# A change to a kernel

A Trainium2 kernel in raw Bass. Each change is traced through the code before it is run; then its result is given, and at the end why.

## The inputs

From the reference program:

~~~python
D_MODEL = 2048
BATCH = 1
SEQ = 256
DEPTH = 1
MLA_HEADS = 16
MLA_Q_RANK = 512
MLA_KV_RANK = 256
MLA_NOPE_DIM = 128
MLA_ROPE_DIM = 64
MLA_V_DIM = 128
ROPE_THETA = 10000.0
SWA_Q_HEADS = 32
SWA_KV_HEADS = 4
SWA_HEAD_DIM = 64
SWA_GROUP = SWA_Q_HEADS // SWA_KV_HEADS
WINDOW = 128
BLOCK = 128
REL_BUCKETS = 32
REL_MAX_DIST = 128
D_FF = 5632
CONV_WIDTH = 3
N_BRANCHES = 2
EPS = 1e-6
MLA_WIDTH = MLA_HEADS * MLA_V_DIM
SWA_WIDTH = SWA_Q_HEADS * SWA_HEAD_DIM
SWA_KV_WIDTH = SWA_KV_HEADS * SWA_HEAD_DIM
IN_SPLITS = (MLA_Q_RANK, MLA_KV_RANK, MLA_ROPE_DIM, SWA_WIDTH, SWA_KV_WIDTH, SWA_KV_WIDTH, N_BRANCHES * D_MODEL)
IN_COLS = MLA_Q_RANK + MLA_KV_RANK + MLA_ROPE_DIM + SWA_WIDTH + 2 * SWA_KV_WIDTH + N_BRANCHES * D_MODEL
HEAD_DIM = 128
GRID_W = 64
Q_BLOCK = 128
A_Q_HEADS = 8
A_KV_HEADS = 2
A_GROUP = A_Q_HEADS // A_KV_HEADS
B_HEADS = 8
WIN_ROWS_MAX = 8
WIN_COLS = 16
A_WIDTH = A_Q_HEADS * HEAD_DIM
B_WIDTH = B_HEADS * HEAD_DIM
D_FF_2 = 4 * D_MODEL
def setup_inputs(seed=0):
    out = dict(first_inputs(seed))
    for name, value in second_inputs(seed + 1).items():
        if name != "x":
            out[name + "_2"] = value
    return out
def setup_inputs(seed=0):
    import zlib
    import numpy as np
    out = dict(_drawn_inputs(seed))
    spreads = {}
    factors = {'ffn_conv_b': 8.0,
     'q_norm_2': 8.0,
     'k_norm_2': 8.0,
     'pre_ple_norm_2': 7.006,
     'post_ple_norm_2': 2.73,
     'rel_pos_bias_2': 6.293}
    for name, (base, spread) in spreads.items():
        noise = np.random.default_rng([zlib.crc32(name.encode()), seed]).standard_normal(out[name].shape)
        drawn = base * np.exp(spread * noise) if base else spread * noise
        out[name] = __import__('jax').numpy.asarray(drawn.astype(out[name].dtype))
    for name, factor in factors.items():
        out[name] = (out[name] * factor).astype(out[name].dtype)
    return out
~~~

## The kernel

This version passes the check below. Parts that the changes do not touch are left out, as marked.

~~~python
import math
from contextlib import ExitStack
import numpy as np
import concourse.bass as bass
from concourse import mybir
F32 = mybir.dt.float32
F32R = mybir.dt.float32r
ALU = mybir.AluOpType
ACT = mybir.ActivationFunctionType
AX_X = mybir.AxisListType.X
P = 128
SEQ = 256
TB = SEQ // P
D = 2048
KT = D // P
# ... lines 16 to 18 left out
H1A, H1B = 32, FF1 // P - 32
H2A = FF2 // P // 2
MLA_HEADS = 16
SWA_HEADS = 32
# ... lines 23 to 25 left out
COLS = 512
UNIT = 2048
# ... lines 28 to 33 left out
HEAD_SCALE = 1.0 / math.sqrt(128)
BAND = 3 * P
# ... lines 36 to 43 stand in the diff
_u = 0
for _n, (_c, _) in STAGES.items():
    UNIT0[_n] = _u
    _u += _c
UNITS = _u
# ... lines 49 to 59 stand in the diff
               ("dn2a", 4), ("dn2b", 4), ("proj", 4), ("gate", 4)):
    CHUNKS[_n] = _c
# ... lines 62 to 72 left out
N_SWA, N_MLA, N_A2, N_B2 = SWA_HEADS // 2, MLA_HEADS // 2, 4, 4
def attention_jobs(block):
# ... lines 75 to 80 stand in the diff
    units, group = STAGES[name]
    turns = units // group
    if turns > 1:
        with engine.Fori(0, turns) as i:
            for k in range(group):
                body(i, k)
    else:
        for k in range(units):
            body(0, k)
class Steps:
    def __init__(self, engine, sem):
        self.engine, self.sem, self.n, self.i, self.per, self.at = engine, sem, 0, 0, 0, 0
    def loop(self, i, per):
        self.i, self.per, self.at = i, per, 0
# ... lines 95 to 105 left out
def program(nc, stream, x, consts, params, post_gains, bucket_table, bucket_hot, rpb, p_t, out):
    with ExitStack() as ctx:
        base = (nc.sbuf_base + 63) // 64 * 64
        KB = 1024
        def at(name, kb, shape, dtype=F32):
            return nc.alloc_sbuf_tensor_at(name, shape, dtype, offset=base + int(kb * KB))
        def sem(name):
            return ctx.enter_context(nc.semaphore(name))
# ... lines 114 to 116 left out
        xt_hi = at("xt_hi", 64, [P, KT, SEQ], F32R)
        xt_lo = at("xt_lo", 80, [P, KT, SEQ], F32R)
        qs = at("qs", 96, [P, 16, TB, P])
        qn = at("qn", 112, [P, 16, TB, P])
# ... lines 121 to 131 left out
        pr1 = at("pr1", 174, [P, 3, 2, BAND])
# ... lines 133 to 140 stand in the diff
        res = at("res", 112, [P, TB, D])
        hid_hi = at("hid_hi", 128, [P, 32, SEQ], F32R)
        hid_lo = at("hid_lo", 160, [P, 32, SEQ], F32R)
        v2 = at("v2", 128, [P, TB, 1280])
        ka2 = at("ka2", 138, [P, 2, SEQ])
# ... lines 146 to 152 stand in the diff
        hn_a = at("hn_a", 177, [P, SEQ])
        hn_b = at("hn_b", 178, [P, SEQ])
        pr2 = at("pr2", 96, [P, 3, 2, 2, SEQ])
        pt2 = at("pt2", 180, [P, 2, 2, 2, SEQ])
# ... lines 157 to 164 left out
        squares_hid = at("squares_hid", 154, [P, TB, COLS])
        yg_xt = at("yg_xt", 64, [P, TB, D])
        yg_hid = at("yg_hid", 128, [P, TB, D])
        yg_gate = at("yg_gate", 160, [P, TB, D])
        gain_xt = at("gain_xt", 84, [P, D])
        gain_hid = at("gain_hid", 176, [P, D])
        conv = at("conv", 203.5, [P, SEQ])
# ... lines 172 to 178 stand in the diff
        sw_bias = at("sw_bias", 199.5, [P, 2, 2, SEQ])
# ... lines 180 to 182 left out
        ps = ctx.enter_context(nc.psum_tensor("ps", [P, 8, COLS], F32))
        band_dram = nc.dram_tensor("band_bias", (SWA_HEADS, BAND), F32, kind="Internal").ap()
# ... lines 185 to 202 left out
        hi_ready, lo_ready, weights_used = sem("hi_ready"), sem("lo_ready"), sem("weights_used")
        t_act, t_dve, c_act, c_dve = sem("t_act"), sem("t_dve"), sem("c_act"), sem("c_dve")
# ... lines 205 to 207 left out
        added, squared, meaned, rstd_ready, normed = (
            sem(n) for n in ("added", "squared", "meaned", "rstd_ready", "normed"))
# ... lines 210 to 215 left out
        kr_moved, kr_ready, kr_copied, ks_copied = (
            sem(n) for n in ("kr_moved", "kr_ready", "kr_copied", "ks_copied"))
        qr_swapped, qr_ready = sem("qr_swapped"), sem("qr_ready")
        bias_in, bias_masked = [sem("bias_in0"), sem("bias_in1")], sem("bias_masked")
        scored, minus_max, exp_done, denom_ready, p_normed, p_turned = (
# ... lines 221 to 228 stand in the diff
        pe_in, pe_hi_ready, pe_lo_ready, sig_ready, e_ready = (
            sem(n) for n in ("pe_in", "pe_hi_ready", "pe_lo_ready", "sig_ready", "e_ready"))
        out_done, y_squared = sem("out_done"), sem("y_squared")
        def flat(ap):
            return ap.rearrange("p a b -> p (a b)")
        def halves(ap):
            return ap.rearrange("p (a t) -> p a t", t=P)
        block = ctx.enter_context(nc.Block())
# ... lines 237 to 258 left out
        def _(pe):
# ... lines 260 to 275 left out
            def all_tiles_read(name):
                _, a, d = TILES[name]
                pe.wait_ge(t_act, a) if a else None
                pe.wait_ge(t_dve, d) if d else None
            def chunks_read(n):
                if n > 0:
# ... lines 282 to 287 stand in the diff
                    for j in range(2):
                        s = half_at(name, i, k, j)
                        wh = w_hi[:, s, :].rearrange("p (c n) -> p c n", n=P)
                        wl = w_lo[:, s, :].rearrange("p (c n) -> p c n", n=P)
                        hi, lo = acts(k)
                        for c in range(8):
                            kt = 8 * j + c
                            if name in AFTER_NORM and k == 0 and kt % 2 == 0:
                                xt_ready(kt + 2)
                            dst = ps[:, (t0 + k) % 4, 0:SEQ]
# ... lines 298 to 305 stand in the diff
                    ch, g = k // per_chunk, k % per_chunk
                    if g == 0 and (ch >= 1 or not isinstance(i, int)):
                        step = group // per_chunk
                        n = c0 + ch - 1
                        pe.wait_ge(c_act, i * step + n)
# ... lines 311 to 313 left out
                    for j in range(2):
                        s = half_at(name, i, k, j)
                        for c in range(2):
# ... lines 317 to 320 left out
                            for tb in range(TB):
                                dst = ps[:, 4 + 2 * ((c0 + ch) % 2) + tb, :]
                                last = three(dst, (hi, lo), (w_hi, w_lo),
# ... lines 324 to 331 stand in the diff
                counts["norm"] += 1
                all_tiles_read(tiles)
# ... lines 334 to 348 left out
            all_tiles_read("qs")
            t_stage("qs", xt, lambda i, k: tile_free("qs", i, k))
# ... lines 351 to 396 left out
            def narrow(name, hi, lo, first_kt, chunks=range(4)):
                for ch in chunks:
# ... lines 399 to 405 left out
                                         (slice(None), s, slice(kt * COLS, (kt + 1) * COLS)), kt == 0, kt == 1)
# ... lines 407 to 413 stand in the diff
                def scores(n):
                    kind, j = jobs[n]
                    g = g0 + n
                    if n >= 2 and jobs[n - 2][0] == "a2":
                        pe.wait_ge(exp_done, g - 1)
# ... lines 419 to 425 stand in the diff
                            last = mm(bank[:, SEQ:BAND], qs[half, j, 0, :], ks[half, j // 4, 0:P],
# ... lines 427 to 440 left out
                def turn(n):
# ... lines 442 to 444 left out
                        pe.wait_ge(pt_act, g)
# ... lines 446 to 452 stand in the diff
                            pe.transpose(bank[:, P:SEQ], pr[:, 0:P], ident)
# ... lines 454 to 461 left out
                def values(n):
# ... lines 463 to 467 left out
                    if g >= 2:
                        pe.wait_ge(o_act, g - 1)
# ... lines 470 to 476 stand in the diff
                                dst = ps[64 * h:64 * h + 64, 6 + g % 2, 0:SEQ]
# ... lines 478 to 492 left out
                for n in range(len(jobs) + 2):
                    if n + 1 < len(jobs):
                        scores(n + 1)
                    if n >= 2:
# ... lines 497 to 521 stand in the diff
            def ffn(up, down, per_chunk, per_tile):
                all_tiles_read(up)
                if per_tile == 2:
                    def free(i, k):
                        if k >= 4 or not isinstance(i, int):
                            pe.wait_ge(t_dve, i * 4 + (TILES[up][2] + k - 3))
                else:
                    def free(i, k):
                        if k >= 4 or not isinstance(i, int):
                            pe.wait_ge(hid_product, i * 4 + (HID0[up] + k - 3))
# ... lines 532 to 564 left out
            all_tiles_read("qk2")
            for k in range(26):
# ... lines 567 to 573 left out
                for j in range(2):
# ... lines 575 to 581 left out
                    last.then_inc(weights_used, 1)
                if 1 <= k <= 10:
# ... lines 584 to 596 stand in the diff
            pe.wait_ge(pe_lo_ready, 1)
# ... lines 598 to 603 left out
        def _(act):
# ... lines 605 to 614 left out
            def ahead(name, i, k):
                h = 2 * (UNIT0[name] + k) + LEAD
                step = 2 * STAGES[name][1]
                split_hi(h, i, step)
                split_hi(h + 1, i, step)
            def used(name, i, k, j=1):
                act.wait_ge(weights_used, i * (2 * STAGES[name][1]) + (2 * (UNIT0[name] + k) + j + 1))
# ... lines 622 to 632 left out
            def turned_hi(banks):
# ... lines 634 to 636 left out
                for kt in range(KT):
                    act.wait_ge(turned, 8 * e + 4 + kt // 4 + 1)
# ... lines 639 to 649 stand in the diff
                        for tb in range(TB):
                            ins = activation(junk[:, tb, :], y[:, tb, bass.ds(i * (bound * COLS) + ch * COLS, COLS)],
                                             ACT.Square, scale=D ** -0.5,
                                             accum_out=stat[:, bass.ds(i * bound + (tb * 5 + ch), 1)])
                        ins.then_inc(c_act, 1)
                stage_loop(nc.scalar, name, body)
# ... lines 656 to 706 left out
            for k in range(2):
                ahead("kvv", 0, k)
                for j in range(2):
                    ch = 2 * k + j
# ... lines 711 to 717 stand in the diff
                def exponentials(n):
# ... lines 719 to 728 left out
                    for h in range(2):
                        for blk in range(TB):
                            bias = nm[:, 4 * r + 2 * h + blk:4 * r + 2 * h + blk + 1]
                            total = rs[:, 4 * r + 2 * h + blk:4 * r + 2 * h + blk + 1]
                            if blockno == 1:
                                dst = pr1[:, g % 3, h, 0:SEQ] if blk else pr1[:, g % 3, h, SEQ:BAND]
# ... lines 735 to 741 stand in the diff
                                src, scale = dst, 1.0
                            last = activation(dst, src, ACT.Exp, bias=bias, scale=scale, accum_out=total)
                    last.then_inc(exp_done, 1)
                def turned_out(n):
# ... lines 746 to 748 left out
                        act.wait_ge(pv_done, g - 1)
# ... lines 750 to 762 stand in the diff
                        activation(qn[:, 2 * j:2 * j + 2, :, :].rearrange("p h a t -> p (h a t)"), src, ACT.Copy
                                   ).then_inc(o_act, 1)
                    elif kind == "a2":
                        activation(flat(xt_hi[:, 2 * j:2 * j + 2, :]), src, ACT.Copy).then_inc(o_act, 1)
# ... lines 767 to 769 left out
                for n in range(len(jobs) + 2):
                    if n >= 2:
                        turned_out(n - 2)
                    if n < len(jobs):
# ... lines 774 to 797 stand in the diff
# ... lines 798 to 801 left out
                def body(i, k):
                    ahead(name, i, k)
                    if k % 2:
                        n = i * 2 + (HID0[name] + k // 2 + 1)
                        act.wait_ge(conved, n)
                        activation(act_tmp[:, :], conv[:, :], ACT.Gelu_apprx_tanh).then_inc(activated, 1)
                        act.wait_ge(hid_product, n)
                        activation(hid_hi[:, bass.ds(i * 2 + k // 2, 1), :].rearrange("p a t -> p (a t)"),
                                   hid_f[:, :], ACT.Copy).then_inc(hid_hi_ready, 1)
# ... lines 811 to 813 left out
                def body(i, k):
                    ahead(name, i, k)
                    used(name, i, k)
                    n = HID0[name] + k
                    act.wait_ge(hid_product, i * 4 + n)
                    act.wait_ge(hid_hi_ready, i * 4 + n)
                    activation(act_tmp[:, :], ps[:, (TILES[name][0] + k) % 4, 0:SEQ], ACT.Relu).then_inc(t_act, 1)
                    act.wait_ge(t_act, i * 4 + (TILES[name][1] + k + 1))
                    activation(hid_hi[:, bass.ds(i * 4 + k, 1), :].rearrange("p a t -> p (a t)"),
                               act_tmp[:, :], ACT.Square).then_inc(hid_hi_ready, 1)
# ... lines 824 to 826 left out
                def body(i, k):
                    ahead(name, i, k)
                    if k % per_chunk == per_chunk - 1:
                        used(name, i, k)
                        act.wait_ge(c_dve, i * (STAGES[name][1] // per_chunk) + (CHUNKS[name] + k // per_chunk + 1))
                        act.sem_inc(c_act, 1)
# ... lines 833 to 847 left out
            for k in range(26):
# ... lines 849 to 864 left out
                if 1 <= k <= 10:
# ... lines 866 to 869 left out
# ... lines 870 to 877 stand in the diff
            relu_ffn("up2a")
# ... lines 879 to 916 left out
        def _(dve):
# ... lines 918 to 926 left out
            def ahead(name, i, k):
                h = 2 * (UNIT0[name] + k) + LEAD
                stp = 2 * STAGES[name][1]
                split_lo(h, i, stp)
                split_lo(h + 1, i, stp)
            def used(name, i, k, j=1):
                dve.wait_ge(weights_used, i * (2 * STAGES[name][1]) + (2 * (UNIT0[name] + k) + j + 1))
# ... lines 934 to 1013 left out
                    nc.vector.tensor_copy(dst, halves(ps[:, (TILES["qs"][0] + k) % 4, 0:SEQ])[:, :, ::-1]).then_inc(t_dve, 1)
# ... lines 1015 to 1053 left out
            for k in range(2):
                ahead("kvv", 0, k)
                for j in range(2):
                    ch = 2 * k + j
# ... lines 1058 to 1064 stand in the diff
                def maxima(n):
# ... lines 1066 to 1068 left out
                    dve.wait_ge(scored, g + 1)
# ... lines 1070 to 1087 stand in the diff
                        step(nc.vector.tensor_reduce(mm_, pr, AX_X, ALU.max))
                        ts(m, mm_, -1.0, None, ALU.mult).then_inc(minus_max, 1)
# ... lines 1090 to 1137 left out
                def turned_out(n):
                    g = g0 + n
# ... lines 1140 to 1152 stand in the diff
                           ALU.subtract).then_inc(o_dve, 1)
                    else:
                        dve.wait_ge(o_act, g + 1)
# ... lines 1156 to 1159 left out
                for n in range(len(jobs) + 3):
# ... lines 1161 to 1164 left out
                    if blockno == 2 and n >= 3:
# ... lines 1166 to 1201 stand in the diff
                        b = 4 + 2 * ((c0 + ch) % 2)
                        cols = bass.ds(i * (chunks * COLS) + ch * COLS, COLS)
                        if add:
                            tt(y[:, :, cols], ps[:, b:b + 2, :], y[:, :, cols], ALU.add).then_inc(c_dve, 1)
# ... lines 1206 to 1249 left out
                def body(i, k):
                    ahead(name, i, k)
                    used(name, i, k)
                    n = HID0[name] + k + 1
                    dve.wait_ge(t_act, i * 4 + (TILES[name][1] + k + 1))
                    dve.wait_ge(hid_lo_ready, i * 4 + (n - 1))
                    stt(out=hid_f[:, :], in0=ps[:, (TILES[name][0] + k) % 4, 0:SEQ], scalar=0.0, in1=act_tmp[:, :],
                        op0=ALU.max, op1=ALU.mult).then_inc(hid_product, 1)
                    dve.wait_ge(hid_product, i * 4 + n)
                    dve.wait_ge(hid_hi_ready, i * 4 + n)
                    at_ = bass.ds(i * 4 + k, 1)
                    tt(hid_lo[:, at_, :].rearrange("p a t -> p (a t)"), hid_f[:, :],
                       hid_hi[:, at_, :].rearrange("p a t -> p (a t)").bitcast(F32), ALU.subtract
                       ).then_inc(hid_lo_ready, 1)
# ... lines 1264 to 1280 left out
            for k in range(26):
# ... lines 1282 to 1288 left out
                if 1 <= k <= 10:
# ... lines 1290 to 1297 left out
                    tt(hn_a[:, :], hn_a[:, :], hn_b[:, :], ALU.add)
# ... lines 1299 to 1306 stand in the diff
            relu_ffn("up2a")
            take("dn2a", H2A // 4)
            relu_ffn("up2b")
            dve.wait_ge(c_dve, CHUNKS["dn2b"])
# ... lines 1311 to 1342 left out
        def _(pool):
            dma = nc.gpsimd.dma_start
# ... lines 1345 to 1352 stand in the diff
            dma(hot[:, :], bucket_hot).then_inc(table_in, 16)
# ... lines 1354 to 1383 left out
            dma(res[:, :, :], x.rearrange("(t p) d -> p t d", p=P)).then_inc(res_in, 16)
            power()
            pre_powers()
# ... lines 1387 to 1411 stand in the diff
            power()
# ... lines 1413 to 1432 left out
    c0 = np.clip(col - 8, 0, 48)[:, None]
# ... lines 1434 to 1459 left out
def _stream(a):
    w = a["w_in"][0]
    cq, ckv, kr, q_s, k_s, v_s, g = np.split(w, np.cumsum([512, 256, 64, 2048, 256, 256]), axis=1)
# ... lines 1463 to 1469 stand in the diff
    pairs = np.stack([_t_units(up[:, :FF1]), _t_units(up[:, FF1:])], 1)
    down = a["ffn_w_down"][0]
    w2 = a["w_in_2"][0]
    qa, ka, va, qb, kb, vb = np.split(w2, np.cumsum([1024, 256, 256, 1024, 1024]), axis=1)
# ... lines 1474 to 1515 left out
~~~

## The check

Each version is built for the chip and then run in the instruction-level simulator with its race detector on. The run must end, and the outputs must be finite and agree with the reference within bounds. A version can fail by a data race, a semaphore race, a deadlock, NaN or inf, wrong values, a read of memory that it has not written, or a refusal by the build. The simulator fills memory that was never written with NaN and refuses most reads of bytes that still belong to an earlier tile.

## Change 1, to the kernel above

~~~diff
--- before.py
+++ after.py
@@ -36,8 +36,8 @@
 RPB_W = 31 + 2 * 48
 STAGES = {
     "cq": (8, 8), "k1": (3, 3), "qs": (16, 4), "qup": (6, 6), "kvk": (2, 2), "kvv": (2, 2),
-    "merge": (64, 4), "wout": (16, 8), "upA": (2 * H1A, 4), "dnA": (H1A, 16), "upB": (2 * H1B, 4),
-    "dnB": (H1B, H1B), "v2": (10, 10), "qk2": (26, 26), "wo2": (16, 8), "up2a": (H2A, 4),
+    "gate0": (2, 2), "merge": (56, 8), "mergeZ": (6, 6), "wout": (16, 8), "upA": (2 * H1A, 4), "dnA": (H1A, 16), "upB": (2 * H1B, 4),
+    "dnB": (H1B, H1B), "v2": (10, 10), "qk2": (26, 26), "wo2": (16, 16), "up2a": (H2A, 4),
     "dn2a": (H2A, 16), "up2b": (H2A, 4), "dn2b": (H2A, 16), "proj": (2, 2), "gate": (16, 16),
 }
 UNIT0 = {}
@@ -49,11 +49,18 @@
 TILES = {}
 _t = _a = _d = 0
 for _n, _c, _ca, _cd in (("k1", 3, 2, 1), ("qs", 16, 8, 8), ("qup", 24, 12, 12), ("kvk", 16, 8, 8),
-                         ("merge", 64, 32, 32), ("upA", 2 * H1A, 0, 2 * H1A), ("upB", 2 * H1B, 0, 2 * H1B),
+                         ("gate0", 2, 2, 0), ("merge", 56, 28, 28), ("mergeZ", 6, 2, 4), ("upA", 2 * H1A, 0, 2 * H1A), ("upB", 2 * H1B, 0, 2 * H1B),
                          ("qk2", 26, 18, 8), ("up2a", H2A, H2A, 0), ("up2b", H2A, H2A, 0)):
     TILES[_n] = (_t, _a, _d)
     _t, _a, _d = (_t + _c + 3) // 4 * 4, _a + _ca, _d + _cd
 TILES["end"] = (_t, _a, _d)
+MERGE = {
+    "gate0": [("gate", 0, 0), ("gate", 0, 1)],
+    "merge": [("gate", 1, 0), ("gate", 1, 1), ("out", 0, 1), ("out", 0, 0),
+              ("gate", 2, 0), ("gate", 2, 1), ("out", 1, 1), ("out", 1, 0)],
+    "mergeZ": [("gate", 1, 0), ("gate", 1, 1), ("out", 0, 1), ("out", 0, 0), ("out", 1, 1), ("out", 1, 0)],
+}
+MERGE_TILE0 = {"gate0": 0, "merge": 0, "mergeZ": 14}
 CHUNKS = {}
 _c = 0
 for _n, _k in (("cq", 2), ("kvv", 4), ("wout", 4), ("dnA", 4), ("dnB", 4), ("v2", 5), ("wo2", 4),
@@ -75,6 +82,9 @@
     if block == 1:
         return [("swa", j) for j in range(N_SWA)] + [("mla", j) for j in range(N_MLA)]
     return [("a2", j) for j in range(N_A2)] + [("b2", j) for j in range(N_B2)]
+def score_pair(block, g):
+    return 2 * (g % 2) if block == 1 else 6 - 2 * (g % 2)
+TURN_BANK, VALUE_BANK = {1: 4, 2: 0}, {1: 6, 2: 2}
 def score_reads(g):
     return g + 1 if g < N_SWA + N_MLA else g + 1 - N_A2
 def stage_loop(engine, name, body):
@@ -133,8 +143,8 @@
         pt1 = at("pt1", 183, [P, 2, 2, BAND])
         os_lo = at("os_lo", 96, [P, 16, SEQ], F32R)
         om_lo = at("om_lo", 112, [P, 16, SEQ], F32R)
-        om_hi = at("om_hi", 128, [P, 16, SEQ], F32R)
-        os_hi = at("os_hi", 144, [P, 16, SEQ], F32R)
+        os_hi = at("os_hi", 128, [P, 16, SEQ], F32R)
+        om_hi = at("om_hi", 144, [P, 16, SEQ], F32R)
         mg_hi = at("mg_hi", 160, [P, 16, SEQ], F32R)
         mg_lo = at("mg_lo", 176, [P, 16, SEQ], F32R)
         y = at("y", 96, [P, TB, D])
@@ -146,7 +156,7 @@
         qa2 = at("qa2", 140, [P, 8, TB, P])
         qb2 = at("qb2", 148, [P, 8, TB, P])
         kb2 = at("kb2", 156, [P, 8, SEQ])
-        nb_bias = at("nb_bias", 164, [P, 2, 2, 2, SEQ])
+        nb_bias = [at(f"nb_bias{j}", kb, [P, 2, 2, SEQ]) for j, kb in enumerate((164, 168, 188, 108))]
         hn_x = at("hn_x", 172, [P, 2, SEQ])
         hn_sq = at("hn_sq", 174, [P, 2, SEQ])
         hn_r = at("hn_r", 176, [P, SEQ])
@@ -172,7 +182,7 @@
         act_tmp = at("act_tmp", 204.5, [P, SEQ])
         hid_f = at("hid_f", 205.5, [P, SEQ])
         kr = at("kr", 203.5, [P, SEQ])
-        sg = at("sg", 203.5, [P, 2, SEQ])
+        sg = at("sg", 199.5, [P, 2, 2, SEQ])
         mg_f = at("mg_f", 205.5, [P, SEQ])
         rope_b = at("rope_b", 205.5, [P, SEQ])
         stat = at("stat", 206.5, [P, 104])
@@ -221,8 +231,9 @@
             sem(n) for n in ("scored", "minus_max", "exp_done", "denom_ready", "p_normed", "p_turned"))
         score_read, sink_exp = sem("score_read"), sem("sink_exp")
         pt_act, pt_dve, pv_done, o_act, o_dve = (sem(n) for n in ("pt_act", "pt_dve", "pv_done", "o_act", "o_dve"))
-        om_hi_ready, om_lo_ready, gate_sig, merged, mg_hi_ready, mg_lo_ready = (
-            sem(n) for n in ("om_hi_ready", "om_lo_ready", "gate_sig", "merged", "mg_hi_ready", "mg_lo_ready"))
+        os_hi_ready, os_lo_ready, om_hi_ready, om_lo_ready, merged, mg_hi_ready, mg_lo_ready = (
+            sem(n) for n in ("os_hi_ready", "os_lo_ready", "om_hi_ready", "om_lo_ready", "merged", "mg_hi_ready",
+                             "mg_lo_ready"))
         conved, activated, hid_product, hid_hi_ready, hid_lo_ready = (
             sem(n) for n in ("conved", "activated", "hid_product", "hid_hi_ready", "hid_lo_ready"))
         hn_scaled, hn_summed, hn_rooted, hn_done = (sem(n) for n in ("hn_scaled", "hn_summed", "hn_rooted", "hn_done"))
@@ -282,6 +293,8 @@
                     pe.wait_ge(c_act, n)
                     pe.wait_ge(c_dve, n)
             def t_stage(name, acts, free):
+                stage_loop(nc.tensor, name, t_body(name, acts, free))
+            def t_body(name, acts, free):
                 t0 = TILES[name][0]
                 def body(i, k):
                     free(i, k)
@@ -298,8 +311,11 @@
                             last = three(dst, (wh, wl), (hi, lo), (slice(None), c), (slice(None), kt),
                                          kt == 0, kt == KT - 1)
                         last.then_inc(weights_used, 1)
-                stage_loop(nc.tensor, name, body)
-            def n_stage(name, per_chunk, hi, lo, ready=None):
+                return body
+            def n_stage(name, per_chunk, hi, lo):
+                chunks_read(CHUNKS[name])
+                stage_loop(nc.tensor, name, n_body(name, per_chunk, hi, lo))
+            def n_body(name, per_chunk, hi, lo, ready=None):
                 c0 = CHUNKS[name]
                 group = STAGES[name][1]
                 def body(i, k):
@@ -324,8 +340,7 @@
                                              (slice(None), kt, slice(tb * P, (tb + 1) * P)), cols,
                                              kt == 0, kt == 4 * per_chunk - 1)
                         last.then_inc(weights_used, 1)
-                chunks_read(c0)
-                stage_loop(nc.tensor, name, body)
+                return body
             counts = {"norm": 0, "job": 0}
             def pre_norm(tiles, chunks, banks):
                 e = counts["norm"]
@@ -407,7 +422,7 @@
                     last.then_inc(weights_used, 1)
             pe.wait_ge(qr_ready, 8)
             narrow("kvv", ct_hi, ct_lo, 4)
-            def attend(blockno):
+            def attend(blockno, between):
                 jobs = attention_jobs(blockno)
                 g0 = counts["job"]
                 counts["job"] += len(jobs)
@@ -419,7 +434,7 @@
                     elif n >= 2:
                         pe.wait_ge(score_read, score_reads(g - 2))
                     for h in range(2):
-                        bank = ps[:, 2 * (g % 2) + h, :]
+                        bank = ps[:, score_pair(blockno, g) + h, :]
                         half = slice(64 * h, 64 * h + 64)
                         if kind == "swa":
                             mm(bank[:, 0:SEQ], qs[half, j, 1, :], ks[half, j // 4, :], start=True, stop=True)
@@ -446,7 +461,7 @@
                     if blockno == 2 and n >= 1:
                         pe.wait_ge(pt_dve, n)
                     for h in range(2):
-                        bank = ps[:, 4 + h, :]
+                        bank = ps[:, TURN_BANK[blockno] + h, :]
                         if blockno == 1:
                             pr = pr1[:, g % 3, h, :]
                             pe.transpose(bank[:, 0:P], pr[:, SEQ:BAND], ident)
@@ -470,7 +485,7 @@
                     if blockno == 2 and n >= 2:
                         pe.wait_ge(o_dve, n - 1)
                     for h in range(2):
-                        dst = ps[:, 6 + g % 2, h * SEQ:(h + 1) * SEQ]
+                        dst = ps[:, VALUE_BANK[blockno] + g % 2, h * SEQ:(h + 1) * SEQ]
                         if blockno == 1:
                             pt = pt1[:, g % 2, h, :]
                             if kind == "swa":
@@ -497,25 +512,37 @@
                         values(n - 2)
                     if 1 <= n <= len(jobs):
                         turn(n - 1)
-            all_tiles_read("merge")
+                    for work in between.get(n - len(jobs) + 1, ()):
+                        work()
+            def merge(name):
+                _, ta, td = TILES[name]
+                ahead_of = {kind: [sum(u[0] == kind for u in MERGE[name][:k]) for k in range(len(MERGE[name]))]
+                            for kind in ("gate", "out")}
+                operands = [(om_hi, om_lo), (os_hi, os_lo)]
+                def free(i, k):
+                    kind, _, branch = MERGE[name][k]
+                    if name == "gate0":
+                        pe.wait_ge(score_read, N_SWA + N_MLA - 1)
+                    elif kind == "gate":
+                        pe.wait_ge(t_act, i * 4 + (ta + ahead_of["gate"][k] - 1))
+                    else:
+                        if name == "mergeZ" and k >= 4:
+                            pe.wait_ge(t_act, ta + k - 3)
+                        elif td + ahead_of["out"][k] > 1 or not isinstance(i, int):
+                            n = td + ahead_of["out"][k] - 1
+                            pe.wait_ge(t_dve, i * 4 + n)
+                        pe.wait_ge(om_lo_ready if branch == 0 else os_lo_ready, 4)
+                return t_body(name, lambda k: (xt_hi, xt_lo) if MERGE[name][k][0] == "gate"
+                              else operands[MERGE[name][k][2]], free)
+            all_tiles_read("gate0")
             chunks_read(6)
             pe.wait_ge(kr_copied, 16)
             pe.wait_ge(ks_copied, 32)
-            attend(1)
+            gate0 = merge("gate0")
+            attend(1, {0: [lambda: gate0(0, 0)], 1: [lambda: gate0(0, 1)]})
             pe.wait_ge(score_read, N_SWA + N_MLA)
-            _, ta, td = TILES["merge"]
-            def merge_free(i, k):
-                if k == 0:
-                    pe.wait_ge(t_act, i * 2 + (ta - 1))
-                elif k == 1:
-                    pe.wait_ge(t_act, i * 2 + ta)
-                elif k == 2:
-                    pe.wait_ge(t_dve, i * 2 + (td - 1))
-                    pe.wait_ge(om_lo_ready, 8)
-                else:
-                    pe.wait_ge(t_dve, i * 2 + td)
-            operands = [(xt_hi, xt_lo), (xt_hi, xt_lo), (om_hi, om_lo), (os_hi, os_lo)]
-            t_stage("merge", lambda k: operands[k], merge_free)
+            for name in ("merge", "mergeZ"):
+                stage_loop(nc.tensor, name, merge(name))
             pe.wait_ge(o_act, N_SWA + N_MLA)
             pe.wait_ge(mg_lo_ready, 16)
             n_stage("wout", 4, mg_hi, mg_lo)
@@ -584,13 +611,19 @@
                     head_sums(k - 1)
             all_tiles_read("up2a")
             pe.wait_ge(hn_done, 10)
-            attend(2)
             jobs = N_SWA + N_MLA + N_A2 + N_B2
-            pe.wait_ge(o_act, jobs)
-            pe.wait_ge(o_dve, N_A2 + N_B2)
-            pe.wait_ge(score_read, score_reads(jobs - 1))
-            pe.wait_ge(exp_done, jobs)
-            n_stage("wo2", 4, xt_hi, xt_lo)
+            def heads_ready(i, k):
+                if k < 4:
+                    pe.wait_ge(o_act, N_SWA + N_MLA + 2 * k + 2)
+                    pe.wait_ge(o_dve, 2 * k + 2)
+                if k == 0:
+                    pe.wait_ge(score_read, score_reads(jobs - 2))
+                if k == 4:
+                    pe.wait_ge(score_read, score_reads(jobs - 1))
+            wo2 = n_body("wo2", 4, xt_hi, xt_lo, heads_ready)
+            attend(2, {0: [lambda: wo2(0, 0)], 1: [lambda: wo2(0, 1)]})
+            for k in range(2, STAGES["wo2"][0]):
+                wo2(0, k)
             pre_norm("up2a", CHUNKS["dn2a"], BANKS_T)
             ffn("up2a", "dn2a", H2A // 4, 1)
             ffn("up2b", "dn2b", H2A // 4, 1)
@@ -639,11 +672,12 @@
                     c = G_PRE + e * KT + kt
                     activation(xt_hi[:, kt, :], ps[:, banks[kt // 2], (kt % 2) * SEQ:(kt % 2 + 1) * SEQ], ACT.Copy,
                                scale=par[:, c:c + 1]).then_inc(xt_hi_ready, 1)
-            def chunk_squares(name, per_chunk, junk):
+            def chunk_squares(name, per_chunk, junk, begun=0):
                 c0 = CHUNKS[name]
                 bound = STAGES[name][1] // per_chunk
                 def body(i, k):
-                    ahead(name, i, k)
+                    if k >= begun:
+                        ahead(name, i, k)
                     if k % per_chunk == per_chunk - 1:
                         ch = k // per_chunk
                         act.wait_ge(c_dve, i * bound + (c0 + ch + 1))
@@ -711,7 +745,7 @@
                     used("kvv", 0, k, j)
                     activation(v1[:, 0, ch * COLS:(ch + 1) * COLS], ps[:, 4 + 2 * ((CHUNKS["kvv"] + ch) % 2), :],
                                ACT.Copy).then_inc(c_act, 1)
-            def attend(blockno):
+            def attend(blockno, between):
                 jobs = attention_jobs(blockno)
                 g0 = counts["job"]
                 counts["job"] += len(jobs)
@@ -735,7 +769,7 @@
                             else:
                                 dst = pr2[:, g % 3, h, blk, :]
                             if kind == "a2":
-                                src, scale = ps[:, 2 * r + h, blk * SEQ:(blk + 1) * SEQ], HEAD_SCALE
+                                src, scale = ps[:, score_pair(blockno, g) + h, blk * SEQ:(blk + 1) * SEQ], HEAD_SCALE
                                 if h == 0 and blk == 0:
                                     act.wait_ge(p_turned, g - 2)
                             else:
@@ -750,13 +784,13 @@
                     if blockno == 1:
                         activation(pt1[:, g % 2, :, :], ps[:, 4:6, 0:BAND], ACT.Copy).then_inc(pt_act, 1)
                     else:
-                        activation(pt2[:, g % 2, 0, :, :].rearrange("p a b -> p (a b)"), ps[:, 4, :], ACT.Copy
+                        activation(pt2[:, g % 2, 0, :, :].rearrange("p a b -> p (a b)"), ps[:, 0, :], ACT.Copy
                                    ).then_inc(pt_act, 1)
                 def outputs(n):
                     kind, j = jobs[n]
                     g = g0 + n
                     act.wait_ge(pv_done, g + 1)
-                    src = ps[:, 6 + g % 2, :]
+                    src = ps[:, VALUE_BANK[blockno] + g % 2, :]
                     if kind == "swa":
                         activation(qs[:, j, :, ::-1], halves(src[:, 0:SEQ]), ACT.Copy).then_inc(o_act, 1)
                     elif kind == "mla":
@@ -774,24 +808,42 @@
                         exponentials(n)
                     if n >= 2:
                         outputs(n - 2)
-            attend(1)
+                    for work in between.get(n - len(jobs) + 1, ()):
+                        work()
+            def outputs_hi(src, dst, q, done):
+                activation(flat(dst[:, 4 * q:4 * q + 4, :]),
+                           src[:, 4 * q:4 * q + 4, :, :].rearrange("p a b c -> p (a b c)"), ACT.Copy).then_inc(done, 1)
+            def os_hi_part(qq):
+                act.wait_ge(scored, N_SWA + N_MLA)
+                act.wait_ge(o_act, N_SWA)
+                for q in qq:
+                    outputs_hi(qs, os_hi, q, os_hi_ready)
+            def merge(name):
+                _, ta, td = TILES[name]
+                def body(i, k):
+                    ahead(name, i, k)
+                    kind, place, branch = MERGE[name][k]
+                    tile = MERGE_TILE0[name] + place
+                    if kind == "gate":
+                        used(name, i, k)
+                        if tile >= 2:
+                            act.wait_ge(merged, i * 2 + (tile - 1))
+                        activation(sg[:, place % 2, branch, :], ps[:, (TILES[name][0] + k) % 4, 0:SEQ], ACT.Sigmoid
+                                   ).then_inc(t_act, 1)
+                    elif branch == 0:
+                        act.wait_ge(merged, i * 2 + (tile + 1))
+                        dst = mg_hi[:, tile:tile + 1, :] if isinstance(i, int) else mg_hi[:, bass.ds(i * 2 + tile, 1), :]
+                        activation(dst.rearrange("p a t -> p (a t)"), mg_f[:, :], ACT.Copy).then_inc(mg_hi_ready, 1)
+                return body
+            gate0 = merge("gate0")
+            attend(1, {0: [lambda: os_hi_part((0, 1)), lambda: gate0(0, 0)],
+                       1: [lambda: os_hi_part((2, 3)), lambda: gate0(0, 1)]})
             act.wait_ge(o_act, N_SWA + N_MLA)
             act.wait_ge(pv_done, N_SWA + N_MLA)
             for q in range(4):
-                for src, dst in ((qn, om_hi), (qs, os_hi)):
-                    activation(flat(dst[:, 4 * q:4 * q + 4, :]),
-                               src[:, 4 * q:4 * q + 4, :, :].rearrange("p a b c -> p (a b c)"), ACT.Copy
-                               ).then_inc(om_hi_ready, 1)
-            def merge(i, k):
-                ahead("merge", i, k)
-                if k < 2:
-                    used("merge", i, k)
-                    activation(sg[:, k, :], ps[:, (TILES["merge"][0] + k) % 4, 0:SEQ], ACT.Sigmoid).then_inc(t_act, 1)
-                if k == 3:
-                    act.wait_ge(merged, i + 1)
-                    activation(mg_hi[:, bass.ds(i, 1), :].rearrange("p a t -> p (a t)"), mg_f[:, :], ACT.Copy
-                               ).then_inc(mg_hi_ready, 1)
-            stage_loop(nc.scalar, "merge", merge)
+                outputs_hi(qn, om_hi, q, om_hi_ready)
+            for name in ("merge", "mergeZ"):
+                stage_loop(nc.scalar, name, merge(name))
             chunk_squares("wout", 4, squares_hid)
             counts["post"] += 1
             row_squares()
@@ -870,8 +922,8 @@
                     activation(hn_r[:, :], ps[:, 4 + n % 4, 0:SEQ], ACT.Sqrt, scale=1.0 / P, bias=eps_col
                                ).then_inc(hn_rooted, 1)
             act.wait_ge(weights_used, 2 * UNIT0["wo2"])
-            attend(2)
-            chunk_squares("wo2", 4, squares_hid)
+            attend(2, {0: [lambda: ahead("wo2", 0, 0)], 1: [lambda: ahead("wo2", 0, 1)]})
+            chunk_squares("wo2", 4, squares_hid, begun=2)
             counts["post"] += 1
             row_squares()
             turned_hi(BANKS_T)
@@ -1058,7 +1110,7 @@
                     used("kvv", 0, k, j)
                     nc.vector.tensor_copy(v1[:, 1, ch * COLS:(ch + 1) * COLS],
                                           ps[:, 5 + 2 * ((CHUNKS["kvv"] + ch) % 2), :]).then_inc(c_dve, 1)
-            def attend(blockno):
+            def attend(blockno, between):
                 jobs = attention_jobs(blockno)
                 g0 = counts["job"]
                 counts["job"] += len(jobs)
@@ -1070,18 +1122,18 @@
                     m = nm[:, 4 * r:4 * r + 4]
                     if kind == "a2":
                         mm_ = mx[:, 6 * r:6 * r + 4]
-                        step(nc.vector.tensor_reduce(mm_, ps[:, 2 * r:2 * r + 2, :].rearrange("p h (b k) -> p h b k", k=SEQ),
+                        step(nc.vector.tensor_reduce(mm_, ps[:, score_pair(2, g):score_pair(2, g) + 2, :].rearrange("p h (b k) -> p h b k", k=SEQ),
                                                      AX_X, ALU.max))
                         ts(m, mm_, -HEAD_SCALE, None, ALU.mult).then_inc(minus_max, 1)
                         return
                     if g >= 3:
                         dve.wait_ge(p_turned, g - 2)
-                    banks = ps[:, 2 * r:2 * r + 2, :]
+                    banks = ps[:, score_pair(blockno, g):score_pair(blockno, g) + 2, :]
                     if kind == "b2":
                         dve.wait_ge(bias_masked, j + 1)
                         pr = pr2[:, g % 3, :, :, :].rearrange("p h b k -> p (h b) k")
                         stt(out=pr2[:, g % 3, :, :, :].rearrange("p h b k -> p h (b k)"), in0=banks, scalar=HEAD_SCALE,
-                            in1=nb_bias[:, j % 2, :, :, :].rearrange("p h b k -> p h (b k)"),
+                            in1=nb_bias[j].rearrange("p h b k -> p h (b k)"),
                             op0=ALU.mult, op1=ALU.add).then_inc(score_read, 1)
                         dve.wait_ge(score_read, score_reads(g))
                         mm_ = mx[:, 6 * r:6 * r + 4]
@@ -1140,13 +1192,13 @@
                     dve.wait_ge(p_turned, g + 1)
                     if g >= 2:
                         dve.wait_ge(pv_done, g - 1)
-                    nc.vector.tensor_copy(pt2[:, g % 2, 1, :, :].rearrange("p a b -> p (a b)"), ps[:, 5, :]
+                    nc.vector.tensor_copy(pt2[:, g % 2, 1, :, :].rearrange("p a b -> p (a b)"), ps[:, 1, :]
                                           ).then_inc(pt_dve, 1)
                 def outputs(n):
                     kind, j = jobs[n]
                     g = g0 + n
                     dve.wait_ge(pv_done, g + 1)
-                    src = ps[:, 6 + g % 2, :]
+                    src = ps[:, VALUE_BANK[blockno] + g % 2, :]
                     if kind == "a2":
                         dve.wait_ge(o_act, g + 1)
                         tt(flat(xt_lo[:, 2 * j:2 * j + 2, :]), src, flat(xt_hi[:, 2 * j:2 * j + 2, :]).bitcast(F32),
@@ -1166,36 +1218,55 @@
                         outputs(n - 3)
                     if 1 <= n <= len(jobs):
                         denominators(n - 1)
-            attend(1)
+                    for work in between.get(n - len(jobs) + 1, ()):
+                        work()
+            def outputs_lo(src, hi, lo, hi_done, done, q):
+                dve.wait_ge(hi_done, q + 1)
+                tt(flat(lo[:, 4 * q:4 * q + 4, :]), src[:, 4 * q:4 * q + 4, :, :].rearrange("p a b c -> p (a b c)"),
+                   flat(hi[:, 4 * q:4 * q + 4, :]).bitcast(F32), ALU.subtract).then_inc(done, 1)
+            def os_lo_part(qq):
+                for q in qq:
+                    outputs_lo(qs, os_hi, os_lo, os_hi_ready, os_lo_ready, q)
+            attend(1, {1: [lambda: ahead("gate0", 0, 0), lambda: os_lo_part((0, 1)), lambda: os_lo_part((2, 3)),
+                           lambda: ahead("gate0", 0, 1)]})
             for q in range(4):
-                for c, (src, hi, lo) in enumerate(((qn, om_hi, om_lo), (qs, os_hi, os_lo))):
-                    dve.wait_ge(om_hi_ready, 2 * q + c + 1)
-                    tt(flat(lo[:, 4 * q:4 * q + 4, :]), src[:, 4 * q:4 * q + 4, :, :].rearrange("p a b c -> p (a b c)"),
-                       flat(hi[:, 4 * q:4 * q + 4, :]).bitcast(F32), ALU.subtract).then_inc(om_lo_ready, 1)
-            _, ta, td = TILES["merge"]
-            def merge(i, k):
-                ahead("merge", i, k)
-                if k >= 2:
-                    used("merge", i, k)
-                    dve.wait_ge(t_act, i * 2 + (ta + k - 1))
-                    tt(sg[:, k - 2, :], ps[:, (TILES["merge"][0] + k) % 4, 0:SEQ], sg[:, k - 2, :], ALU.mult
-                       ).then_inc(t_dve, 1)
-                if k == 3:
-                    dve.wait_ge(t_dve, i * 2 + (td + 2))
-                    tt(mg_f[:, :], sg[:, 0, :], sg[:, 1, :], ALU.add).then_inc(merged, 1)
-                    dve.wait_ge(merged, i + 1)
-                    dve.wait_ge(mg_hi_ready, i + 1)
-                    tt(mg_lo[:, bass.ds(i, 1), :].rearrange("p a t -> p (a t)"), mg_f[:, :],
-                       mg_hi[:, bass.ds(i, 1), :].rearrange("p a t -> p (a t)").bitcast(F32), ALU.subtract
+                outputs_lo(qn, om_hi, om_lo, om_hi_ready, om_lo_ready, q)
+            def merge(name):
+                _, ta, td = TILES[name]
+                outs = [sum(u[0] == "out" for u in MERGE[name][:k]) for k in range(len(MERGE[name]))]
+                def body(i, k):
+                    ahead(name, i, k)
+                    kind, place, branch = MERGE[name][k]
+                    tile = MERGE_TILE0[name] + place
+                    if kind == "gate":
+                        return
+                    used(name, i, k)
+                    dve.wait_ge(t_act, i * 4 + (TILES["gate0"][1] + 2 * tile + 2))
+                    g = sg[:, place % 2, branch, :]
+                    tt(g, ps[:, (TILES[name][0] + k) % 4, 0:SEQ], g, ALU.mult).then_inc(t_dve, 1)
+                    if branch:
+                        return
+                    dve.wait_ge(t_dve, i * 4 + (td + outs[k] + 1))
+                    if isinstance(i, int) or tile:
+                        dve.wait_ge(mg_lo_ready, i * 2 + tile)
+                    tt(mg_f[:, :], sg[:, place % 2, 0, :], sg[:, place % 2, 1, :], ALU.add).then_inc(merged, 1)
+                    dve.wait_ge(merged, i * 2 + (tile + 1))
+                    dve.wait_ge(mg_hi_ready, i * 2 + (tile + 1))
+                    at_ = bass.ds(i * 2 + tile, 1)
+                    tt(mg_lo[:, at_, :].rearrange("p a t -> p (a t)"), mg_f[:, :],
+                       mg_hi[:, at_, :].rearrange("p a t -> p (a t)").bitcast(F32), ALU.subtract
                        ).then_inc(mg_lo_ready, 1)
-            stage_loop(nc.vector, "merge", merge)
-            def take(name, per_chunk, add=False, yg=None, gain=None):
+                return body
+            for name in ("merge", "mergeZ"):
+                stage_loop(nc.vector, name, merge(name))
+            def take(name, per_chunk, add=False, yg=None, gain=None, begun=0):
                 c0 = CHUNKS[name]
                 chunks = STAGES[name][1] // per_chunk
                 if yg is not None:
                     dve.wait_ge(post_in, 16 * (counts["post"] + 1))
                 def body(i, k):
-                    ahead(name, i, k)
+                    if k >= begun:
+                        ahead(name, i, k)
                     if k % per_chunk == per_chunk - 1:
                         ch = k // per_chunk
                         used(name, i, k)
@@ -1299,8 +1370,8 @@
                     step(nc.vector.reciprocal(hn_r[:, :], hn_r[:, :]))
                     dst = ka2[:, n, :] if n < 2 else qa2[:, n - 2, :, :].rearrange("p a t -> p (a t)")
                     tt(dst, hn_a[:, :], hn_r[:, :], ALU.mult).then_inc(hn_done, 1)
-            attend(2)
-            take("wo2", 4, yg=yg_hid, gain=gain_hid)
+            attend(2, {0: [lambda: ahead("wo2", 0, 0)], 1: [lambda: ahead("wo2", 0, 1)]})
+            take("wo2", 4, yg=yg_hid, gain=gain_hid, begun=2)
             dve.wait_ge(c_act, CHUNKS["wo2"] + 4)
             post_norm(yg_hid)
             turned_lo(BANKS_T, pre_norm())
@@ -1345,8 +1416,8 @@
             tt = nc.gpsimd.tensor_tensor
             dma(cst[:, :], consts).then_inc(consts_in, 16)
             dma(par[:, :], params).then_inc(params_in, 16)
-            def load_gains(tile, norm, stage):
-                pool.wait_ge(weights_used, 2 * UNIT0[stage] + 1)
+            def load_gains(tile, norm, stage, unit=0):
+                pool.wait_ge(weights_used, 2 * (UNIT0[stage] + unit) + 1)
                 src = bass.AP(tensor=post_gains.tensor, offset=norm * D, ap=[[0, P], [1, D]])
                 dma(tile[:, :], src).then_inc(post_in, 16)
             dma(table[0:BUCKETS, :], bucket_table).then_inc(table_in, 16)
@@ -1387,25 +1458,23 @@
             load_gains(gain_xt, 1, "dnB")
             power()
             pre_powers()
-            pool.wait_ge(weights_used, 2 * UNIT0["v2"])
+            pool.wait_ge(weights_used, 2 * UNIT0["v2"] + 1)
             nb = cst[:, C_NB:C_NB + 64]
             for j in range(N_B2):
-                if j >= 2:
-                    pool.wait_ge(minus_max, N_SWA + N_MLA + N_A2 + j - 1)
                 for h in range(2):
                     for blk in range(TB):
                         for r in range(2):
                             head = 2 * j + h
                             off = (head * 15 + 7 - (2 * blk + 1 - r)) * RPB_W
                             src = bass.AP(tensor=rpb.tensor, offset=off, ap=[[1, 64], [RPB_W, 4], [1, 64]])
-                            dma(nb_bias[64 * r:64 * r + 64, j % 2, h, blk, :].rearrange("p (a b) -> p a b", b=64),
+                            dma(nb_bias[j][64 * r:64 * r + 64, h, blk, :].rearrange("p (a b) -> p a b", b=64),
                                 src).then_inc(bias_in[j % 2], 16)
                 pool.wait_ge(bias_in[j % 2], 16 * (N_SWA + 8 * (j // 2 + 1)))
-                v = nb_bias[:, j % 2, :, :, :].rearrange("p h b (a k) -> p (h b a) k", k=64)
+                v = nb_bias[j].rearrange("p h b (a k) -> p (h b a) k", k=64)
                 m = nb.rearrange("p (a k) -> p a k", a=1).broadcast_to([P, 16, 64])
                 tt(v, v, m, ALU.add).then_inc(bias_masked, 1)
             dma(pe_t[:, :, :], p_t).then_inc(pe_in, 16)
-            load_gains(gain_hid, 2, "wo2")
+            load_gains(gain_hid, 2, "wo2", 2)
             power()
             pre_powers()
             load_gains(gain_xt, 3, "dn2b")
@@ -1463,7 +1532,10 @@
     kr_sw = np.concatenate([kr[:, 32:], kr[:, :32]], 1)
     g = _t_units(g)
     om, os_ = _t_units(a["w_o_mla"][0]), _t_units(a["w_o_swa"][0])
-    merge = np.stack([g[:16], g[16:], om, os_], 1).reshape(64, P, UNIT)
+    gates, outs = (g[:16], g[16:]), (om, os_)
+    order = [(kind, MERGE_TILE0[name] + turn * 2 + place, branch) for name in ("gate0", "merge", "mergeZ")
+             for turn in range(STAGES[name][0] // STAGES[name][1]) for kind, place, branch in MERGE[name]]
+    merge = np.stack([(gates if kind == "gate" else outs)[branch][tile] for kind, tile, branch in order])
     qu = a["mla_w_q_up"][0].reshape(512, 16, 192)
     kvu = a["mla_w_kv_up"][0].reshape(256, 16, 256)
     up = a["ffn_w_up"][0]
~~~

### Trace

1. The diff in order:
- STAGES/TILES/MERGE: merge becomes gate0 (2), merge (56 by 8) and mergeZ (6); wo2 becomes one turn of 16.
- `score_pair`, TURN_BANK, VALUE_BANK: block 2 takes scores in 6/7 and 4/5, turns in 0/1, values in 2/3.
- os_hi and om_hi swap (128/144). nb_bias becomes four 4 KiB tiles at 164, 168, 188, 108. sg becomes [P,2,2,SEQ] at 199.5.
- Semaphores: os_hi_ready and os_lo_ready added, gate_sig removed.
- PE: t_body and n_body split out; attend takes `between`; gate0 enters the tail of attend(1), wo2 units 0 and 1 the tail of attend(2).
- ACT and DVE: matching hooks, new merge bodies, `begun`.
- Pool: bias loads lose the `minus_max` wait; the v2 wait gains 1; gain_hid waits for wo2 unit 2.
- `_stream`: weight order.

2. Stream order. Units: 2+56+6 = 64, as before. gate0 holds gate tile 0. Merge turn i holds gates 2i+1 and 2i+2, outs 2i and 2i+1. Turn 6 reaches gates 13, 14 and outs 12, 13. mergeZ (base 14) holds gate 15 and outs 14, 15. `order` computes `MERGE_TILE0[name] + turn * 2 + place`, the same numbers. Branch 0 pairs g[:16] with om, as before.

3. Does a gate matmul overwrite an unread bank? Tile bases are multiples of 4, so bank = k%4. Let A and D be gate0's act and dve bases; merge has A+2 and D, mergeZ A+30 and D+28. Merge k=0 waits `t_act` A+1+4i. At i=0 that is gate0's bank 0 read; at i=1 it is A+5, the sigmoid of turn 0 k=4. mergeZ k=0 waits A+29, turn 6's k=4 (A+2+24+3). All match.

4. Outs. Merge k=2 waits `t_dve` D-1+4i; turn i-1's k=6 is increment D+4(i-1)+3, the same. k=6 waits D+4i+1, the read of k=2. mergeZ k=2 waits D+27. mergeZ k=4 reuses bank 0 after its gate, waiting `ta + k - 3` = A+31; k=5 waits A+32. Correct. The totals, 32 act and 32 dve, keep upA's base.

5. Is sg slot 1 overwritten too soon? At k=0 of turn i≥1, tile is 1, so `if tile >= 2` emits no wait. The slot's former user is tile 2i-1, whose merge is count 2i. ACT's preceding item, k=7 of turn i-1, waits `merged` >= (i-1)*2+2 = 2i. The queue wait covers it. Slot 0 waits 2i+1; mergeZ waits 14.

6. DVE merge. Tile g waits `t_act` A+2g+2, both its gates: 14 gives A+30, 15 gives A+32. The add waits its own product (`td + outs[k] + 1`: D+2, D+4). Rewriting mg_f at tile 0 of a later turn has no `mg_lo_ready` wait, but the previous subtraction precedes two products on DVE whose completion is awaited. The Trainium skill calls VectorE's queue strict FIFO and says a semaphore or an intervening op removes the same-engine read-after-write hazard. ACT's read of mg_f was closed by the `mg_hi_ready` wait.

7. gate0 inside attend(1). Key 0 is n=23, key 1 n=24. Scores of g=22 are in banks 0/1, g=23 in 2/3. `score_read` >= 23 frees 0/1 before gate0 writes 0 and 1. sg covers sw_bias (199.5 to 203.5); sw_bias is last read for g=15, ordered by `score_read` and then `used`. No overlap in time.

8. os_hi at n=23 waits `scored` 24 and `o_act` 16, so all score operands have been read and all swa outputs written. What occupies 128 to 144 stands in omitted lines; scores operands would be dead. os_lo lies in place on qs; each quarter waits `os_hi_ready` q+1, and the quarters are disjoint. Outs wait 4 on the branch's lo semaphore, matching four increments each. om_hi waits `pv_done` 24.

9. Deadlock in that tail? ACT at n=23 waits for gate0 unit 0, which PE issues after values(21) and turn(22). Those need turned_out(21), earlier in ACT's n=23, and denominators(22) from DVE's n=23. PE's gate0 unit 1 may need DVE's `ahead("gate0", 0, 0)`, which DVE issues first at n=24, before any os_lo wait. os_lo's second half needs ACT at n=24 after outputs(22), that is PE values(22), ahead of gate0 unit 1. No cycle appears.

10. Block 2 banks. g=24 takes 6/7, g=25 takes 4/5; `hn_done` 10 precedes them. Banks 0 to 3 were released by `all_tiles_read("up2a")`. ACT reads turn bank 0, DVE bank 1, both read 2+g%2, and maxima and exponentials use `score_pair`. Consistent.

11. wo2 early. CHUNKS["wo2"] = 2+4+4+4+4+5 = 23, so chunk 0 uses 6/7, last held by g=30; `score_reads(30)` = 27 is awaited. Chunk 1 at k=4 uses 4/5, held by g=31; 28 is awaited. Unit k reads kt 4k to 4k+3, made by jobs 2k and 2k+1: `o_act` 24+2k+2, `o_dve` 2k+2. k=3 gives 32 and 8, covering values banks before pre_norm. The removed `exp_done` wait is implied by the turns from unit 1 on; for unit 0 turn(6) implies the 31 of g=30. Whether n_body calls `ready` as ready(i, k) stands in omitted lines, as do other callers of n_stage.

12. Cycle in that tail? Unit 0 at n=7 follows values(5) and turn(6), supplied by ACT and DVE before their own `ahead` at n=7. Unit 1 at n=8 needs `o_dve` 4, outputs(3) at DVE's n=6. DVE's outputs(7) at n=10 waits for values(7) and for ACT's outputs(7). Progress holds. `begun=2` skips exactly the two aheads already made. With bound 4 the stat columns tb*5+ch are the former ones.

13. nb_bias memory. pr2 is 12 KiB from 96, ending at 108; pt2 is 8 KiB from 180, ending at 188. The tiles fit at 108 to 112 and 188 to 192. Is y (96 to 112) still read when the DMA starts? The wait of 2*UNIT0["v2"]+1 needs a v2 matmul finished, which stands on PE behind the norm's transposes of y; y's readers are done. y's next writes come from DVE's take, after its own read of the bias, whose `score_read` it awaits. Each j waits its full `bias_in` before j+2 shares the semaphore. pe_t now loads earlier; its address is in an omitted line.

14. gain_hid (176 to 184) overlaps pt2. Its wait is on wo2 unit 2, issued after values(7). Closed.

15. `nb_bias[j].rearrange` applies to the allocated tensor without an index; every other printed use indexes first. No printed line shows this refused.

16. No fault follows from the printed code. The riskiest access is nb_bias[3] on y's bytes, closed by the +1 in the v2 wait; the early gate0 write is closed by `score_read` 23. Remaining risk lies in omitted addresses and the handle's rearrange. The forecast is a pass.

Verdict before the run: it passes the check (chance of passing: 79 in 100).

### Result

The version passed the check.

## Why change 1 passed

A near version failed with a data race:

~~~text
RaceCondition: Single-core race (core 0)
WRITE(nb_bias3_87) without proper synchronization with prior op READ(y_75) which is PE instruction #10794, but this WRITE is only synchronized with PE instructions through #10769. The current op is SDMA packets on SWDGE queue 0 (qPoolDynamic) engines 0,1,2,3,4,5,6,7,8,9,10,11,12,13,14,15 (#68 on engine 0).
Prior Instruction I-4439 :  PE Matmult wait:S[normed]>=23 out=[dt.float32@ps_set+128:[[4096, 128], [1, 128]]] in=[dt.float32@cst_100_set:[[1600, 128], [1, 128]], dt.float32@y_75_set+3072:[[4096, 128], [1, 128]]] start_tensor_calc=True stop_tensor_calc=True is_transpose=True tile_size=(128, 128) tile_position=(0, 0) 
[cut]
~~~

From that version to this one:

~~~diff
--- before.py
+++ after.py
@@ -1417,6 +1417,6 @@
             dma(cst[:, :], consts).then_inc(consts_in, 16)
             dma(par[:, :], params).then_inc(params_in, 16)
-            def load_gains(tile, norm, stage):
-                pool.wait_ge(weights_used, 2 * UNIT0[stage] + 1)
+            def load_gains(tile, norm, stage, unit=0):
+                pool.wait_ge(weights_used, 2 * (UNIT0[stage] + unit) + 1)
                 src = bass.AP(tensor=post_gains.tensor, offset=norm * D, ap=[[0, P], [1, D]])
                 dma(tile[:, :], src).then_inc(post_in, 16)
@@ -1459,5 +1459,5 @@
             power()
             pre_powers()
-            pool.wait_ge(weights_used, 2 * UNIT0["v2"])
+            pool.wait_ge(weights_used, 2 * UNIT0["v2"] + 1)
             nb = cst[:, C_NB:C_NB + 64]
             for j in range(N_B2):
@@ -1475,5 +1475,5 @@
                 tt(v, v, m, ALU.add).then_inc(bias_masked, 1)
             dma(pe_t[:, :, :], p_t).then_inc(pe_in, 16)
-            load_gains(gain_hid, 2, "wo2")
+            load_gains(gain_hid, 2, "wo2", 2)
             power()
             pre_powers()
~~~

The easiest place to break is `nb_bias3`. The change puts it at 108, 4 KiB long, inside `y` (96 to 112). Before the second attention, the PE transposes `y` while making the normalised operand for `v2`, and Pool's bias DMAs run on their own queue. The wait printed ahead of them that orders them after PE work is `pool.wait_ge(weights_used, 2 * UNIT0["v2"] + 1)`. The extra increment is attached to the last matmul of the first `v2` half. That matmul stands behind the transposes, and the Trainium skill says MATMULs start and complete in program order, so every PE read of `y` is over.

The near version waited for `2 * UNIT0["v2"]`, which the matmuls before the norm already reach. Its message names the pair: WRITE(nb_bias3_87) against READ(y_75), PE instruction #10794, a transpose waiting `S[normed]>=23`, with the write ordered only through #10769. The deciding rule is from the code and the message: a count reached before the norm orders nothing inside it. The kernel before the change used the old wait safely against this pair because its `nb_bias` began at 164, clear of `y`.

The next writes to `y` are safe too: DVE's `take("wo2", ...)` makes them after its own bias reads, whose `score_read` it has awaited.

On a chip. No chip run of this version is shown, and a pass in the simulator leaves that open.

The trace in hindsight. The forecast was right. Step 13 decided it: it asked whether `y` is still read when the DMA starts and closed that with the added 1, which the near run confirms. Recounted: merge waits A+1+4i, D-1+4i, A+29 and D+27; `CHUNKS["wo2"]` 23; `score_reads` 27 and 28; last heads 32 and 8; `pr2` ending at 108, `pt2` at 188. 

Step 15's doubt about `nb_bias[j].rearrange` and step 11's about how `n_body` calls `ready` are settled for the build and simulator by the pass. Step 8 on the former bytes of `os_hi` and step 13 on `pe_t` rested on left-out lines; the pass showed no race there.

To carry over. When a DMA target is moved onto a buffer that a norm still transposes, check that the semaphore count it waits for can be reached only after those transposes, not merely by the last matmul before them.
